# A change to a kernel

A Trainium2 kernel in Tile for eight cores. Each change is traced through the code before it is run; then its result is given, and at the end why.

## The inputs

From the reference program:

~~~python
D_MODEL = 1024
BATCH = 1
SEQ = 512
DEPTH = 1
MIX_WIDTH = D_MODEL
POOL_WIDTH = MIX_WIDTH // 2
SGU_WIDTH = MIX_WIDTH - POOL_WIDTH
POOL_WINDOWS = (2, 4, 8, 16)
N_POOL_GROUPS = len(POOL_WINDOWS)
POOL_GROUP_DIM = POOL_WIDTH // N_POOL_GROUPS
SGU_HEADS = 4
SGU_HEAD_DIM = SGU_WIDTH // SGU_HEADS
SGU_CHUNK = 128
IN_WIDTH = POOL_WIDTH + 2 * SGU_WIDTH
PEER_HEADS = 8
PEER_N_KEYS = 128
PEER_N_EXPERTS = PEER_N_KEYS * PEER_N_KEYS
PEER_D_QUERY = 256
PEER_D_HALF = PEER_D_QUERY // 2
PEER_TOPK = 16
PEER_TOKEN_BLOCK = 128
NORM_EPS = 1e-6
kernel_name = "hybrid_pool_sgu_peer_block"
_drawn_inputs = setup_float32
def setup_float32(seed: int = 0) -> dict:
    key = jax.random.key(0)
    ks = jax.random.split(key, 20)
    f32 = jnp.float32
    L = DEPTH
    def nrm(k, shape, scale):
        return jax.random.normal(k, shape, f32) * scale
    def gain(k, shape):
        return 1.0 + 0.02 * jax.random.normal(k, shape, f32)
    return {
        "x": jax.random.normal(ks[0], (BATCH, SEQ, D_MODEL), f32),
        "norm_mix": gain(ks[1], (L, D_MODEL)),
        "w_in": nrm(ks[2], (L, D_MODEL, IN_WIDTH), D_MODEL ** -0.5),
        "pool_w": nrm(ks[3], (L, N_POOL_GROUPS, POOL_GROUP_DIM, POOL_GROUP_DIM), POOL_GROUP_DIM ** -0.5),
        "pool_scale": gain(ks[4], (L, N_POOL_GROUPS, POOL_GROUP_DIM)),
        "sgu_ln_g": gain(ks[5], (L, SGU_HEADS, SGU_HEAD_DIM)),
        "sgu_ln_b": nrm(ks[6], (L, SGU_HEADS, SGU_HEAD_DIM), 0.02),
        "sgu_w": nrm(ks[7], (L, SGU_HEADS, SGU_CHUNK, SGU_CHUNK), SGU_CHUNK ** -0.5),
        "sgu_b": gain(ks[8], (L, SGU_HEADS, SGU_CHUNK)),
        "out_norm_pool": gain(ks[9], (L, POOL_WIDTH)),
        "out_norm_sgu": gain(ks[10], (L, SGU_WIDTH)),
        "w_out": nrm(ks[11], (L, MIX_WIDTH, D_MODEL), MIX_WIDTH ** -0.5),
        "norm_ffn": gain(ks[12], (L, D_MODEL)),
        "peer_wq": nrm(ks[13], (L, D_MODEL, PEER_HEADS * PEER_D_QUERY), D_MODEL ** -0.5),
        "peer_keys": nrm(ks[14], (L, 2, PEER_N_KEYS, PEER_D_HALF), PEER_D_HALF ** -0.5),
        "peer_u": nrm(ks[15], (L, PEER_N_EXPERTS, D_MODEL), D_MODEL ** -0.5),
        "peer_v": nrm(ks[16], (L, PEER_N_EXPERTS, D_MODEL), PEER_TOPK ** -0.5),
        "norm_final": gain(ks[17], (D_MODEL,)),
    }
def setup_float32(seed=0):
    import zlib
    import numpy as np
    out = dict(_drawn_inputs(seed))
    spreads = {}
    factors = {'norm_mix': 2.708,
     'pool_scale': 13.423,
     'sgu_ln_g': 32.23,
     'sgu_ln_b': 31.297,
     'sgu_b': 24.341,
     'out_norm_pool': 13.339,
     'out_norm_sgu': 12.338,
     'norm_ffn': 14.993,
     'norm_final': 8.3}
    for name, (base, spread) in spreads.items():
        noise = np.random.default_rng([zlib.crc32(name.encode()), seed]).standard_normal(out[name].shape)
        drawn = base * np.exp(spread * noise) if base else spread * noise
        out[name] = __import__('jax').numpy.asarray(drawn.astype(out[name].dtype))
    for name, factor in factors.items():
        out[name] = (out[name] * factor).astype(out[name].dtype)
    return out
def setup_inputs():
    return {k: jnp.asarray(v).astype(jnp.bfloat16) for k, v in setup_float32(0).items()}
~~~

## The kernel

This version passes the check below.

~~~python
import contextlib
import numpy as np
import ml_dtypes
import concourse.bass as bass
from concourse import mybir
from concourse.replica_groups import get_hbm_peer
F = mybir.ActivationFunctionType
A = mybir.AluOpType
BF = mybir.dt.bfloat16
F32 = mybir.dt.float32
I32 = mybir.dt.int32
GROUPS = [list(range(8))]
EPS = 1e-6
CH = ("core_a", "core_b", "hbm")
WINS = (2, 4, 8, 16)
def input_shard_spec():
    pair = {nm: (None, "hbm", None) for nm in ("sgu_ln_g", "sgu_ln_b", "pool_scale", "sgu_b")}
    return {
        "peer_u": (None, CH, None),
        "peer_v": (None, CH, None),
        "peer_wq": (None, None, CH),
        "sgu_w": (None, "hbm", None, None),
        "pool_w": (None, "hbm", None, None),
        "out_norm_pool": (None, "hbm"),
        "out_norm_sgu": (None, "hbm"),
        **pair,
    }
def _tables():
    tab = np.zeros((8, 128, 768), np.float32)
    for c in range(8):
        start = c // 2 * 128
        tok = [(c % 2 * 64 + i) % 128 for i in range(128)]
        at = {t: i for i, t in enumerate(tok)}
        for i, t in enumerate(tok):
            for g in range(2):
                w = WINS[c % 2 * 2 + g]
                cnt = min(start + t + 1, w)
                for back in range(cnt):
                    if t >= back:
                        tab[c, at[t - back], g * 128 + i] += 1.0 / cnt
                    else:
                        tab[c, 16 + t - back, 512 + g * 128 + i] += 1.0 / cnt
                tab[c, i, g * 128 + i] -= 1.0
            for k, q in enumerate(tok):
                tab[c, k, 256 + i] = q <= t
            tab[c, t, 384 + i] = 1.0
    return tab.reshape(8 * 128, 768).astype(ml_dtypes.bfloat16)
def _statics():
    st = np.zeros((128, 323), np.float32)
    st[:, 0:128] = np.eye(128)
    for p in range(128):
        if p < 64:
            st[p, 128 + p // 4 * 4:128 + p // 4 * 4 + 4] = 1.0 / 1024
        st[p, 192 + 3 + 4 * (p % 16)] = 1.0
        st[p, 259 + p % 64] = 1.0
    return st.astype(ml_dtypes.bfloat16)
class InOrder:
    def __init__(self, engine, keep):
        self.engine, self.keep = engine, keep
    def __getattr__(self, name):
        call = getattr(self.engine, name)
        def run(*args, **kwargs):
            inst = call(*args, **kwargs)
            self.keep(inst)
            return inst
        return run
def kernel(tc, ins, outs):
    nc = tc.nc
    out = outs[0]
    x = ins["x"][0]
    tab_d = nc.inline_tensor(_tables(), name="tab")
    st_d = nc.inline_tensor(_statics(), name="stat")
    x1_d = nc.dram_tensor("x1_d", [64, 1024], F32)
    def behind(a, b):
        tc.add_manual_dep(a.ins, b.ins.name, mybir.DependencyInfo(mybir.DependencyClass.NoSync, mybir.DependencyReason.SCHED_ONLY), reason="queue order")
    last = {}
    def seq(queue, first, end=None):
        if queue in last:
            behind(first, last[queue])
        last[queue] = end or first
    pe = InOrder(nc.tensor, lambda inst: seq("PE", inst))
    dve = InOrder(nc.vector, lambda inst: seq("DVE", inst))
    act_e = InOrder(nc.scalar, lambda inst: seq("ACT", inst))
    def after(dma, inst):
        tc.add_manual_dep(dma.ins, inst.ins.name, mybir.DependencyInfo(mybir.DependencyClass.Sync, mybir.DependencyReason.DATA), reason="load order")
    with contextlib.ExitStack() as es:
        cp = es.enter_context(tc.sbuf_pool(name="cp", bufs=1))
        wk = es.enter_context(tc.sbuf_pool(name="wk", bufs=2))
        big = es.enter_context(tc.sbuf_pool(name="big", bufs=8))
        pp = es.enter_context(tc.psum_pool(name="pp", bufs=2))
        stat = cp.tile([128, 323], BF, name="stat")
        nc.scalar.dma_start(out=stat[:], in_=st_d[:, :])
        ident = stat[:, 0:128]
        vec0 = cp.tile([8, 128], BF, name="vec0")
        nc.sync.dma_start(out=vec0[:], in_=ins["norm_mix"][0].rearrange("(k p) -> k p", p=128))
        pid = nc.sync.partition_id()
        own0 = pid * 64
        xc = wk.tile([128, 1024], BF, name="xc", tag="t2")
        nc.sync.dma_start(out=xc[0:64, :], in_=x[bass.ds(own0, 64), :])
        wi = ins["w_in"][0].rearrange("(k p) n -> p k n", p=128)
        w_vp = big.tile([128, 2, 8, 256], BF, name="w_vp", tag="b8")
        w_v, w_p = w_vp[:, 0], w_vp[:, 1]
        w_u = big.tile([128, 8, 256], BF, name="w_u", tag="b8")
        apid = nc.scalar.partition_id()
        nc.scalar.dma_start(out=xc[64:128, :], in_=x[bass.ds(((apid // 2) * 2 + (apid + 1) % 2) * 64, 64), :])
        h256 = (pid % 2) * 256
        nc.sync.dma_start(out=w_v[:, 0:4, :], in_=wi[:, 0:4, bass.ds(h256 + 1024, 256)])
        xh = wk.tile([16, 1024], BF, name="xh", tag="t2")
        nc.scalar.dma_start(out=xh[:], in_=x[bass.ds(((apid // 2 + 3) % 4) * 128 + 112, 16), :])
        nc.scalar.dma_start(out=w_v[:, 4:8, :], in_=wi[:, 4:8, bass.ds((apid % 2) * 256 + 1024, 256)])
        nc.scalar.preload_act_table(F.Gelu)
        nc.sync.dma_start(out=w_p[:], in_=wi[:, :, bass.ds(h256, 256)])
        tab = cp.tile([128, 768], BF, name="tab")
        nc.sync.dma_start(out=tab[:], in_=tab_d[bass.ds(pid * 128, 128), :])
        ws = cp.tile([128, 2, 2, 64], BF, name="ws")
        wsv = ins["sgu_w"][0].rearrange("h t s -> t h s")
        for a in range(2):
            nc.sync.dma_start(out=ws[:, :, a, :], in_=wsv[:, :, bass.ds(((pid + a) % 2) * 64, 64)])
        nc.sync.dma_start(out=w_u[:], in_=wi[:, :, bass.ds(h256 + 512, 256)])
        wpool = cp.tile([128, 2, 128], BF, name="wpool")
        nc.sync.dma_start(out=wpool[:], in_=ins["pool_w"][0].rearrange("g c d -> c g d"))
        w_o = big.tile([128, 4, 1024], BF, name="w_o", tag="b8")
        wo = ins["w_out"][0].rearrange("(k p) n -> p k n", p=128)
        for i in range(2):
            nc.sync.dma_start(out=w_o[:, 2 * i:2 * i + 2, :], in_=wo[:, bass.ds((pid % 2) * 2 + 4 * i, 2), :])
        vecf = cp.tile([8, 128], BF, name="vecf")
        nc.sync.dma_start(out=vecf[:], in_=ins["norm_ffn"][0].rearrange("(k p) -> k p", p=128))
        xr2 = cp.tile([128, 512], BF, name="xr2")
        for n in range(2):
            nc.sync.dma_start(out=xr2[64 * n:64 * n + 64, :], in_=x[bass.ds(own0, 64), n * 512:(n + 1) * 512])
        wq = wk.tile([128, 8, 256], BF, name="wq", tag="t4", bufs=1)
        keys = cp.tile([128, 2, 128], BF, name="keys")
        nc.sync.dma_start(out=wq[:], in_=ins["peer_wq"][0].rearrange("(k p) n -> p k n", p=128))
        nc.sync.dma_start(out=keys[:], in_=ins["peer_keys"][0].rearrange("p k d -> k p d"))
        VO = {}
        vecs = cp.tile([12, 128], BF, name="vecs")
        o = 0
        for nm, n in (("sgu_ln_g", 2), ("sgu_ln_b", 2), ("pool_scale", 2), ("out_norm_pool", 2), ("out_norm_sgu", 2), ("sgu_b", 2)):
            VO[nm] = o
            src = ins[nm][0]
            if len(src.shape) == 1:
                src = src.rearrange("(k p) -> k p", p=128)
            nc.gpsimd.dma_start(out=vecs[o:o + n, :], in_=src)
            o += n
        NV = o
        uv = ins["peer_u"][0].rearrange("(a b) d -> b a d", b=128)
        vv = ins["peer_v"][0].rearrange("(a b) d -> b a d", b=128)
        uT = cp.tile([128, 16, 8, 128], BF, name="uT")
        u_nat = [big.tile([128, 4, 1024], BF, name=f"u_nat{i}", tag="b8") for i in range(4)]
        v_sb = []
        def load_u(i, lo=0, hi=4):
            return nc.sync.dma_start(out=u_nat[i][:, lo:hi], in_=uv[:, 4 * i + lo:4 * i + hi, :])
        def load_v(i):
            t = big.tile([128, 4, 1024], BF, name=f"v_sb{i}", tag="b8")
            v_sb.append(t)
            return nc.sync.dma_start(out=t[:], in_=vv[:, 4 * i:4 * i + 4, :])
        ones = cp.tile([128, 128], BF, name="ones")
        nc.vector.memset(ones[:], 1.0)
        onesf = cp.tile([128, 128], F32, name="onesf")
        nc.vector.memset(onesf[:], 0.5)
        twin = cp.tile([128, 2, 64], F32, name="twin")
        nc.gpsimd.tensor_scalar(twin[:], stat[:, 259:323].unsqueeze(1).to_broadcast([128, 2, 64]), 1.0 / 1024, None, op0=A.mult)
        eye = cp.tile([128, 128], F32, name="eye")
        nc.gpsimd.tensor_copy(eye[:], ident)
        mhalf = cp.tile([128, 8], F32, name="mhalf")
        nc.vector.memset(mhalf[:], -0.5)
        iota_k = cp.tile([128, 128], I32, name="iota_k")
        nc.gpsimd.iota(iota_k[:], [[1, 128]], channel_multiplier=0)
        def rstd(dst, ss, scale, rows, eng=nc.vector):
            tmp = wk.tile([128, 8], F32, name="rs_t")
            n = ss.shape[-1]
            eng.tensor_scalar(tmp[0:rows, 0:n], ss, scale, EPS, op0=A.mult, op1=A.add)
            return nc.gpsimd.tensor_tensor(dst, tmp[0:rows, 0:n], mhalf[0:rows, 0:n], op=A.pow)
        def gain(nm, n):
            return gains[:, VO[nm]:VO[nm] + n]
        def per_part(g, n):
            return g.unsqueeze(2).to_broadcast([128, g.shape[-1], n])
        def spin(n):
            idle = pp.tile([128, 512], F32, name="idle", tag="tp")
            for _ in range(n):
                pe.matmul(idle[:], lhsT=ones[:], rhs=ones[:].unsqueeze(1).to_broadcast([128, 4, 128]), start=True, stop=True)
        spin(8)
        pv0 = pp.tile([128, 8], BF, name="pv0", tag="tp")
        pe.transpose(pv0[:], vec0[:], ident[0:8, 0:8])
        g_mix = cp.tile([128, 8], F32, name="g_mix")
        dve.tensor_copy(g_mix[:], pv0[:])
        eps_t = cp.tile([128, 1], F32, name="eps_t")
        nc.gpsimd.memset(eps_t[:], EPS)
        ssx = cp.tile([128, 2], F32, name="ssx")
        ivx = cp.tile([128, 2], F32, name="ivx")
        sqx = wk.tile([128, 1024], BF, name="sqx", tag="sq")
        act_e.activation(sqx[:], xc[:], F.Square, accum_out=ssx[:, 0:1])
        sqh = wk.tile([16, 1024], BF, name="sqh", tag="sq")
        act_e.activation(sqh[:], xh[:], F.Square, accum_out=ssx[0:16, 1:2])
        pt = pp.tile([128, 8, 128], BF, name="pt", tag="tp")
        pth = pp.tile([128, 8, 16], BF, name="pth", tag="g")
        hv = cp.tile([128, 8, 128], BF, name="hv")
        hh = cp.tile([128, 8, 16], BF, name="hh")
        for k in range(8):
            pe.transpose(pt[:, k, :], xc[:, k * 128:(k + 1) * 128], ident)
        for k in range(8):
            pe.transpose(pth[:, k, :], xh[:, k * 128:(k + 1) * 128], ident[0:16, 0:16])
        spin(2)
        for j in range(2):
            ks = slice(4 * j, 4 * j + 4)
            dve.tensor_tensor(hv[:, ks], pt[:, ks], per_part(g_mix[:, ks], 128), op=A.mult)
        rstd(ivx[:, 0:1], ssx[:, 0:1], 1.0 / 1024, 128, dve)
        dve.tensor_tensor(hh[:], pth[:], per_part(g_mix[:], 16), op=A.mult)
        rstd(ivx[0:16, 1:2], ssx[0:16, 1:2], 1.0 / 1024, 16, dve)
        def swap(cc, sem, dst, src):
            for arm in tc.SwitchCoreId([mybir.EngineType.Pool], n=128):
                peer = get_hbm_peer(arm.pa)
                assert peer.peer_dma_mask == 0xFFFF
                cc.remote_dma(dst, src, remote_sem=sem, pid=peer.peer_pid, routing_id=peer.peer_routing_id, dma_engine_mask=peer.peer_dma_mask)
            cc.wait_inc(sem, 16, acquire=[dst])
        pz = pp.tile([128, 256], F32, name="pz", tag="mm", bufs=4)
        for k in range(8):
            pe.matmul(pz[:], lhsT=hv[:, k, :], rhs=w_v[:, k, :], start=k == 0, stop=k == 7)
        gv = wk.tile([128, 2, 128], F32, name="gv", bufs=1)
        act_e.activation(gv[:].rearrange("p h c -> p (h c)"), pz[:], F.Gelu, scale=ivx[:, 0:1])
        pz2 = pp.tile([128, 256], F32, name="pz2", tag="mm", bufs=4)
        for k in range(8):
            pe.matmul(pz2[:], lhsT=hv[:, k, :], rhs=w_p[:, k, :], start=k == 0, stop=k == 7)
        pzh = pp.tile([16, 256], F32, name="pzh", tag="g")
        for k in range(8):
            pe.matmul(pzh[:], lhsT=hh[:, k, :], rhs=w_p[:, k, :], start=k == 0, stop=k == 7)
        p_sb = wk.tile([128, 256], BF, name="p_sb", bufs=1)
        act_e.activation(p_sb[:], pz2[:], F.Copy, scale=ivx[:, 0:1])
        ph_sb = wk.tile([16, 256], BF, name="ph_sb", bufs=1)
        act_e.activation(ph_sb[:], pzh[:], F.Copy, scale=ivx[0:16, 1:2])
        st = wk.tile([128, 2, nc.vector.BN_STATS_DIM], F32, name="st", bufs=1)
        ag = wk.tile([128, 2, nc.vector.BN_AGGR_DIM], F32, name="ag", bufs=1)
        for h in range(2):
            dve.bn_stats(st[:, h, :], gv[:, h, :])
        for h in range(2):
            dve.bn_aggr(ag[:, h, :], st[:, h, :])
        riv = wk.tile([128, 2], F32, name="riv", bufs=1)
        rstd(riv[:], ag[:, :, 1], 1.0, 128, dve)
        pv = pp.tile([128, NV], BF, name="pv", tag="tp")
        pe.transpose(pv[:], vecs[0:NV, :], ident[0:NV, 0:NV])
        pw = pp.tile([128, 2, 128], BF, name="pw", tag="tp")
        for h in range(2):
            pe.transpose(pw[:, h, :], ws[:, h].rearrange("t a s -> t (a s)"), tab[:, 384:512])
        gains = cp.tile([128, NV], F32, name="gains")
        dve.tensor_copy(gains[:], pv[:])
        wsT = cp.tile([128, 2, 128], BF, name="wsT")
        dve.tensor_tensor(wsT[:], pw[:], tab[:, 256:384].unsqueeze(1).to_broadcast([128, 2, 128]), op=A.mult)
        bsb = cp.tile([128, 2], BF, name="bsb")
        dve.tensor_copy(bsb[:], gain("sgu_b", 2))
        gp = cp.tile([128, 2], F32, name="gp")
        dve.tensor_tensor(gp[:], gain("pool_scale", 2), gain("out_norm_pool", 2), op=A.mult)
        pd = pp.tile([128, 2, 128], F32, name="pd", tag="mm", bufs=4)
        for g in range(2):
            pe.matmul(pd[:, g, :], lhsT=p_sb[:, g * 128:(g + 1) * 128], rhs=tab[:, g * 128:(g + 1) * 128], start=True, stop=False)
            pe.matmul(pd[:, g, :], lhsT=ph_sb[:, g * 128:(g + 1) * 128], rhs=tab[0:16, 512 + g * 128:640 + g * 128], start=False, stop=True)
        dT = wk.tile([128, 2, 128], BF, name="dT", bufs=1)
        act_e.copy(dT[:], pd[:])
        px = pp.tile([128, 2, 2, 128], F32, name="px", tag="mm", bufs=4)
        pe.matmul(px[:, 0], lhsT=ones[:], rhs=wsT[:], start=True, stop=True)
        for h in range(2):
            pe.matmul(px[:, 1, h], lhsT=bsb[:, h:h + 1].to_broadcast([128, 128]), rhs=tab[:, 384:512], start=True, stop=True)
        vn = wk.tile([128, 2, 128], BF, name="vn", bufs=1)
        for h in range(2):
            dve.tensor_scalar(vn[:, h, :], gv[:, h, :], ag[:, h, 0:1], riv[:, h:h + 1], op0=A.subtract, op1=A.mult)
        Xb = cp.tile([128, 2, 128], F32, name="Xb")
        dve.tensor_tensor(Xb[:], px[:, 0], per_part(gain("sgu_ln_b", 2), 128), op=A.mult)
        dve.tensor_tensor(Xb[:], Xb[:], px[:, 1], op=A.add)
        pu = pp.tile([128, 256], F32, name="pu", tag="mm", bufs=4)
        for k in range(8):
            pe.matmul(pu[:], lhsT=hv[:, k, :], rhs=w_u[:, k, :], start=k == 0, stop=k == 7)
        gu = wk.tile([128, 256], F32, name="gu", bufs=1)
        act_e.activation(gu[:], pu[:], F.Gelu, scale=ivx[:, 0:1])
        pa = pp.tile([128, 2, 128], F32, name="pa", tag="mm", bufs=4)
        for g in range(2):
            pe.matmul(pa[:, g, :], lhsT=wpool[:, g, :], rhs=dT[:, g, :], start=True, stop=True)
        pm = pp.tile([128, 2, 128], F32, name="pm", tag="mm", bufs=4)
        for h in range(2):
            pe.matmul(pm[:, h, :], lhsT=vn[:, h, :], rhs=wsT[:, h, :], start=True, stop=True)
        pgu = pp.tile([128, 2, 128], F32, name="pgu", tag="tp")
        for h in range(2):
            pe.transpose(pgu[:, h, :], gu[:, h * 128:(h + 1) * 128], eye[:])
        spin(3)
        mixT = cp.tile([128, 4, 128], BF, name="mixT")
        sqT = cp.tile([128, 4, 128], BF, name="sqT")
        ym = wk.tile([128, 2, 128], F32, name="ym", bufs=1)
        for h in range(2):
            dve.scalar_tensor_tensor(ym[:, h, :], pm[:, h, :], gain("sgu_ln_g", 2)[:, h:h + 1], Xb[:, h, :], op0=A.mult, op1=A.add)
        dve.tensor_tensor(mixT[:, 0:2, :], pa[:], per_part(gp[:], 128), op=A.mult)
        dve.tensor_tensor(ym[:], ym[:], pgu[:], op=A.mult)
        dve.tensor_tensor(mixT[:, 2:4, :], ym[:], per_part(gain("out_norm_sgu", 2), 128), op=A.mult)
        for g in range(2):
            act_e.activation(sqT[:, g, :], pa[:, g, :], F.Square, scale=gain("pool_scale", 2)[:, g:g + 1])
        act_e.activation(sqT[:, 2:4, :], ym[:], F.Square)
        rv = [cp.tile([128, 257], F32, name=f"rv{i}") for i in range(2)]
        sent = [cp.tile([128, 257], F32, name=f"sent{i}") for i in range(2)]
        ssr = cp.tile([128, 2], F32, name="ssr")
        ssr2 = cp.tile([128, 2], F32, name="ssr2")
        inv2 = cp.tile([128, 2], F32, name="inv2")
        def sum_sq(i):
            pss = pp.tile([128, 2], F32, name="pss", tag="g")
            for o in (1, 0):
                for n in range(2):
                    for g in range(2):
                        pe.matmul(pss[64 * n:64 * n + 64, o:o + 1], lhsT=sqT[:, 2 * i + g, 64 * o:64 * o + 64], rhs=ones[:, 0:1], start=g == 0, stop=g == 1)
            dve.tensor_copy(sent[i][:, 256:257], pss[:, 1:2])
            dve.tensor_scalar(ssr[:, i:i + 1], pss[:, 0:1], 1.0 / 512, EPS, op0=A.mult, op1=A.add)
        def close_sum(i):
            dve.scalar_tensor_tensor(ssr2[:, i:i + 1], rv[i][:, 256:257], 1.0 / 512, ssr[:, i:i + 1], op0=A.mult, op1=A.add)
            if i == 0:
                nc.gpsimd.tensor_tensor(inv2[:, i:i + 1], ssr2[:, i:i + 1], mhalf[:, 0:1], op=A.pow)
            else:
                act_e.activation(ssr2[:, i:i + 1], ssr2[:, i:i + 1], F.Sqrt)
                dve.reciprocal(inv2[:, i:i + 1], ssr2[:, i:i + 1])
        def project(i, o):
            po = pp.tile([128, 512], F32, name="po", tag="mm", bufs=4)
            for n in range(2):
                for g in range(2):
                    pe.matmul(po[64 * n:64 * n + 64, :], lhsT=mixT[:, 2 * i + g, 64 * o:64 * o + 64], rhs=w_o[:, 2 * i + g, n * 512:(n + 1) * 512], start=g == 0, stop=o == 1 and g == 1)
            return po
        def add_other(po, i):
            pe.matmul(po[:], lhsT=ident, rhs=rv[i][:, 0:256].bitcast(BF), start=False, stop=True)
        x1 = wk.tile([128, 512], F32, name="x1", bufs=1)
        hall = cp.tile([128, 8, 8, 64], BF, name="hall")
        with tc.collective(replica_groups=GROUPS, shared_outs=[rv[0][:], rv[1][:], hall[:]], sems=3) as cc:
            sum_sq(0)
            po = project(0, 1)
            act_e.copy(sent[0][:, 0:256].bitcast(BF), po[:])
            swap(cc, cc.sems[0], rv[0][:], sent[0][:])
            sum_sq(1)
            po = project(1, 1)
            gate = nc.scalar.copy(sent[1][:, 0:256].bitcast(BF), po[:])
            seq("ACT", gate)
            swap(cc, cc.sems[1], rv[1][:], sent[1][:])
            seq("ACT", nc.scalar.preload_act_table(F.Sqrt))
            pp1 = project(0, 0)
            pvf = pp.tile([128, 8], BF, name="pvf", tag="g")
            pe.transpose(pvf[:], vecf[:], ident[0:8, 0:8])
            g_ffn = cp.tile([128, 8], F32, name="g_ffn")
            dve.tensor_copy(g_ffn[:], pvf[:])
            ps1 = project(1, 0)
            add_other(pp1, 0)
            add_other(ps1, 1)
            spin(6)
            close_sum(0)
            dve.scalar_tensor_tensor(x1[:], pp1[:], inv2[:, 0:1], xr2[:], op0=A.mult, op1=A.add)
            close_sum(1)
            dve.scalar_tensor_tensor(x1[:], ps1[:], inv2[:, 1:2], x1[:], op0=A.mult, op1=A.add)
            after(load_u(0), gate)
            sqn = wk.tile([128, 1024], BF, name="sqn", tag="sq")
            ssn = cp.tile([128, 1], F32, name="ssn")
            act_e.activation(sqn[:, 0:512], x1[:], F.Square, accum_out=ssn[:])
            px1 = pp.tile([128, 4, 2, 64], F32, name="px1", tag="tp")
            for k in range(4):
                pe.transpose(px1[:, k].rearrange("p n t -> p (n t)"), x1[:, k * 128:(k + 1) * 128], eye[:])
            x1g = wk.tile([128, 8, 64], F32, name="x1g", tag="h")
            dve.tensor_tensor(x1g[:].rearrange("p (n k) t -> p k n t", n=2), px1[:], g_ffn[:].rearrange("p (n k) -> p k n", n=2).unsqueeze(3).to_broadcast([128, 4, 2, 64]), op=A.mult)
            spin(1)
            pn2 = pp.tile([128, 1], F32, name="pn2", tag="g")
            pe.matmul(pn2[:], lhsT=twin[:].rearrange("p n t -> p (n t)"), rhs=ssn[:], start=True, stop=True)
            rms_n = cp.tile([128, 1], F32, name="rms_n")
            act_e.activation(rms_n[:], pn2[:], F.Sqrt, bias=eps_t[:])
            dve.reciprocal(rms_n[:], rms_n[:])
            dgs = cp.tile([128, 64], F32, name="dgs")
            dve.tensor_scalar(dgs[:], stat[:, 259:323], rms_n[:], None, op0=A.mult)
            spin(3)
            ivn = pp.tile([128, 64], F32, name="ivn", tag="g")
            pe.matmul(ivn[:], lhsT=onesf[:], rhs=dgs[:], start=True, stop=True)
            h2T = cp.tile([128, 8, 64], BF, name="h2T")
            h2T_op = dve.tensor_tensor(h2T[:], x1g[:], ivn[:].unsqueeze(1).to_broadcast([128, 8, 64]), op=A.mult)
            mark = cp.tile([1, 1], F32, name="mark")
            recv = cc.sems[2]
            n = cc.remote_dma_broadcast_einops(hall[:], h2T[:], remote_sem=recv, repeat="R p k t -> S p R k t")
            cc.wait_inc(recv, n, acquire=[hall[:]])
            marked = nc.gpsimd.memset(mark[:], 0.0)
            behind(marked, cc.last_trigger)
        pk = pp.tile([128, 2, 128], BF, name="pk", tag="g")
        pw_ = []
        for p in range(2):
            pe.transpose(pk[:, p, :], keys[:, p, :], ident)
        keysT = cp.tile([128, 2, 128], BF, name="keysT")
        seq("ACT", nc.scalar.copy(keysT[:], pk[:]))
        wqT = []
        for p in range(2):
            pt = pp.tile([128, 8, 128], BF, name="ptw", tag="tp")
            for k in range(8):
                pe.transpose(pt[:, k, :], wq[:, k, p * 128:(p + 1) * 128], ident)
            wqT.append(wk.tile([128, 8, 128], BF, name="wqT"))
            if p == 0:
                act_e.copy(wqT[p][:], pt[:])
            else:
                dve.tensor_copy(wqT[p][:], pt[:])
        wqk = cp.tile([128, 8, 2, 128], BF, name="wqk")
        for p in range(2):
            for j in range(2):
                pq = pp.tile([128, 4, 128], F32, name="pq", tag="mm", bufs=4)
                for k in range(4):
                    m = nc.tensor.matmul(pq[:, k, :], lhsT=wqT[p][:, 4 * j + k, :], rhs=keysT[:, p, :], start=True, stop=True)
                    if k % 3 == 0:
                        seq("PE", m)
                seq("ACT", nc.scalar.copy(wqk[:, 4 * j:4 * j + 4, p, :], pq[:]))
        def u_transposes(e):
            pt = pp.tile([128, 8, 128], BF, name="ptu", tag="tp")
            for k in range(8):
                m = nc.tensor.transpose(pt[:, k, :], u_nat[e // 4][:, e % 4, k * 128:(k + 1) * 128], ident)
                if k % 7 == 0:
                    seq("PE", m)
            if e % 2 == 0 or e >= 4:
                seq("ACT", nc.scalar.copy(uT[:, e], pt[:]))
            else:
                seq("DVE", nc.vector.tensor_copy(uT[:, e], pt[:]))
        act = cp.tile([128, 16, 4, 8, 16], BF, name="act")
        def expert_block(e):
            pa_ = pp.tile([128, 512], F32, name="pa_", tag="mm", bufs=4)
            for k in range(8):
                m = nc.tensor.matmul(pa_[:], lhsT=uT[:, e, k, :], rhs=hall[:, :, k, :], start=k == 0, stop=k == 7)
                if k % 7 == 0:
                    seq("PE", m)
            seq("ACT", nc.scalar.activation(act[:, e].rearrange("p i r t -> p r i t"), pa_[:].rearrange("p (r i t) -> p r i t", r=8, i=4), F.Gelu))
        for e in range(2):
            u_transposes(e)
        seq("ACT", nc.scalar.preload_act_table(F.Gelu))
        sk = cp.tile([128, 4, 2, 128], I32, name="sk")
        first_q = None
        for tt in range(4):
            ht = wk.tile([128, 8, 2, 64], BF, name="ht", tag="h")
            nc.vector.tensor_copy(ht[:], hall[:, 2 * tt:2 * tt + 2].rearrange("p r k t -> p k r t"))
            psc = pp.tile([128, 2, 128], F32, name="psc", tag="mm", bufs=4)
            for k in range(8):
                m = nc.tensor.matmul(psc[:], lhsT=ht[:, k].rearrange("p r t -> p (r t)"), rhs=wqk[:, k], start=k == 0, stop=k == 7)
                first_q = first_q or m
                if k % 7 == 0:
                    seq("PE", m)
            nc.vector.scalar_tensor_tensor(sk[:, tt], psc[:].bitcast(I32), -128, iota_k[:].unsqueeze(1).to_broadcast([128, 2, 128]), op0=A.bitwise_and, op1=A.bitwise_or)
        for i in (1, 2, 3):
            after(load_u(i), marked)
        for n in range(2):
            after(nc.sync.dma_start(out=x1_d[:, n * 512:(n + 1) * 512], in_=x1[64 * n:64 * n + 64, :]), first_q)
        for i in (0, 1, 2):
            after(load_v(i), first_q)
        xr = cp.tile([64, 4, 256], F32, name="xr")
        nc.sync.dma_start(out=xr[:], in_=x1_d[:, :].rearrange("(i t) (c f) -> (t c) i f", i=4, c=4))
        nf = cp.tile([64, 256], BF, name="nf")
        nc.sync.dma_start(out=nf[:], in_=ins["norm_final"].rearrange("(o c f) -> o c f", o=1, c=4).to_broadcast([16, 4, 256]))
        blk = cp.tile([64, 64], F32, name="blk")
        nc.gpsimd.tensor_copy(blk[:], stat[0:64, 128:192])
        u_transposes(2)
        expert_block(0)
        u_transposes(3)
        expert_block(1)
        u_transposes(4)
        u_transposes(5)
        expert_block(2)
        u_transposes(6)
        V = cp.tile([128, 4, 2, 16], F32, name="V")
        for tt in range(4):
            for p in range(2):
                row = sk[:, tt, p, :].bitcast(F32)
                nc.vector.max(V[:, tt, p, 0:8], row)
                rep = wk.tile([128, 128], F32, name="rep", bufs=3)
                nc.vector.match_replace(rep[:], V[:, tt, p, 0:8], row, -3.0e38)
                nc.vector.max(V[:, tt, p, 8:16], rep[:])
        GR = ((0, 1, 0, 16), (1, 3, 16, 8), (4, 4, 40, 3), (8, 8, 52, 1))
        NC_ = 60
        mneg = wk.tile([128, 4], F32, name="mneg", bufs=1)
        nc.vector.tensor_tensor(mneg[:], V[:, :, 0, 0], V[:, :, 1, 0], op=A.add)
        v1c = wk.tile([128, 4, 16], F32, name="v1c", bufs=1)
        nc.vector.tensor_tensor(v1c[:], V[:, :, 0, :], mneg[:].unsqueeze(2).to_broadcast([128, 4, 16]), op=A.subtract)
        Vi = V[:].bitcast(I32)
        ia = wk.tile([128, 4, 16], I32, name="ia", bufs=1)
        ib = wk.tile([128, 4, 16], I32, name="ib", bufs=1)
        nc.vector.tensor_scalar(ia[:], Vi[:, :, 0, :], 127, 7, op0=A.bitwise_and, op1=A.logical_shift_left)
        nc.vector.tensor_scalar(ib[:], Vi[:, :, 1, :], 127, None, op0=A.bitwise_and)
        cand = wk.tile([128, 4, NC_], F32, name="cand", bufs=1)
        code = wk.tile([128, 4, NC_], I32, name="code", bufs=1)
        for (i0, ni, o, nj) in GR:
            def grp(t, first):
                if first:
                    return t[:, :, i0:i0 + ni].unsqueeze(3).to_broadcast([128, 4, ni, nj])
                return t[:, :, 0:nj].unsqueeze(2).to_broadcast([128, 4, ni, nj])
            dst = cand[:, :, o:o + ni * nj].rearrange("p t (i j) -> p t i j", j=nj)
            nc.vector.tensor_tensor(dst, grp(v1c, True), grp(V[:, :, 1, :], False), op=A.add)
            dsc = code[:, :, o:o + ni * nj].rearrange("p t (i j) -> p t i j", j=nj)
            nc.vector.tensor_tensor(dsc, grp(ia, True), grp(ib, False), op=A.bitwise_or)
        ec = wk.tile([128, 4 * NC_], F32, name="ec", bufs=1)
        seq("ACT", nc.scalar.activation(ec[:], cand[:].rearrange("p t c -> p (t c)"), F.Exp))
        expert_block(3)
        u_transposes(7)
        u_transposes(8)
        expert_block(4)
        u_transposes(9)
        pkd = wk.tile([128, 4, NC_], I32, name="pkd", bufs=1)
        nc.vector.scalar_tensor_tensor(pkd[:].rearrange("p t c -> p (t c)"), ec[:].bitcast(I32), -16384,
                                       code[:].rearrange("p t c -> p (t c)"), op0=A.bitwise_and, op1=A.bitwise_or)
        P16 = wk.tile([128, 4, 16], F32, name="P16", bufs=1)
        for tt in range(4):
            row = pkd[:, tt, :].bitcast(F32)
            nc.vector.max(P16[:, tt, 0:8], row)
            rep = wk.tile([128, NC_], F32, name="rep2", bufs=3)
            nc.vector.match_replace(rep[:], P16[:, tt, 0:8], row, -1.0)
            nc.vector.max(P16[:, tt, 8:16], rep[:])
        Pi = P16[:].bitcast(I32)
        gi = wk.tile([128, 4, 16], I32, name="gi", bufs=1)
        nc.vector.tensor_scalar(gi[:], Pi, -16384, None, op0=A.bitwise_and)
        Z = wk.tile([128, 4], F32, name="Z", bufs=1)
        nc.vector.tensor_reduce(Z[:], gi[:].bitcast(F32), axis=mybir.AxisListType.X, op=A.add)
        rz = wk.tile([128, 4], F32, name="rz", bufs=1)
        nc.vector.reciprocal(rz[:], Z[:])
        ab = wk.tile([128, 2, 4, 16], I32, name="ab", bufs=1)
        nc.vector.tensor_scalar(ab[:, 0], Pi, 7, 127, op0=A.logical_shift_right, op1=A.bitwise_and)
        nc.vector.tensor_scalar(ab[:, 1], Pi, 127, None, op0=A.bitwise_and)
        rt = wk.tile([128, 4, 3, 16], BF, name="rt", bufs=1)
        nc.vector.tensor_copy(rt[:, :, 0:2, :].rearrange("p t v k -> p v t k"), ab[:])
        nc.vector.tensor_tensor(rt[:, :, 2, :], gi[:].bitcast(F32), rz[:].unsqueeze(2).to_broadcast([128, 4, 16]), op=A.mult)
        prt = pp.tile([48, 4, 128], BF, name="prt", tag="tp")
        for tt in range(4):
            seq("PE", nc.tensor.transpose(prt[:, tt, :], rt[:, tt].rearrange("p v k -> p (v k)"), ident))
        rT = cp.tile([48, 512], BF, name="rT")
        nc.vector.tensor_copy(rT[:], prt[:].rearrange("p t c -> p (t c)"))
        own = cp.tile([128, 3, 64], BF, name="own")
        with tc.collective(replica_groups=GROUPS, shared_outs=[own[:]], sems=1) as cc:
            (recv,) = cc.sems
            n = cc.remote_dma_broadcast_einops(own[:], rT[:], remote_sem=recv, rearrange="R (v k) (S t) -> S (R k) v t", sizes=dict(k=16))
            cc.wait_inc(recv, n, acquire=[own[:]])
        iota2 = cp.tile([128, 128, 16], BF, name="iota2")
        io = nc.gpsimd.iota(iota2[:], [[1, 128], [0, 16]], channel_multiplier=0, allow_small_or_imprecise_dtypes=True)
        after(io, h2T_op)
        RL = [big.tile([128, 2, 128, 16], BF, name=f"RL{j}", tag="b8") for j in range(2)]
        gr2 = [big.tile([128, 2, 8, 16, 16], BF, name=f"gr{j}", tag="b8") for j in range(2)]
        gr = [gr2[j // 2][:, j % 2] for j in range(4)]
        for e in range(5, 9):
            expert_block(e)
            u_transposes(e + 5)
        with tc.collective(replica_groups=GROUPS, shared_outs=[g[:] for g in gr2], sems=4) as cc:
            for j in range(4):
                rl = RL[j % 2]
                ov = own[:, :, 16 * j:16 * j + 16]
                seq("DVE", nc.vector.tensor_tensor(rl[:, 0], iota2[:], ov[:, 0].unsqueeze(1).to_broadcast([128, 128, 16]), op=A.is_equal))
                seq("DVE", nc.vector.tensor_tensor(rl[:, 1], iota2[:], ov[:, 1].unsqueeze(1).to_broadcast([128, 128, 16]), op=A.is_equal))
                seq("DVE", nc.vector.tensor_tensor(rl[:, 1], rl[:, 1], ov[:, 2].unsqueeze(1).to_broadcast([128, 128, 16]), op=A.mult))
                gs = wk.tile([128, 128, 16], BF, name="gs")
                for q in range(4):
                    pg = pp.tile([128, 4, 128], F32, name="pg", tag="g")
                    for t in range(4):
                        m = nc.tensor.matmul(pg[:, t, :], lhsT=rl[:, 1, :, 4 * q + t], rhs=rl[:, 0, :, 4 * q + t], start=True, stop=True)
                        if t % 3 == 0:
                            seq("PE", m)
                    ev = nc.scalar.copy(gs[:, :, 4 * q:4 * q + 4], pg[:].rearrange("p t a -> p a t"))
                    seq("ACT", ev)
                    if (j, q) == (1, 0):
                        after(load_v(3), ev)
                    if q % 2 == 1 and 2 * j + q // 2 < 7:
                        e = 9 + 2 * j + q // 2
                        if e < 11:
                            u_transposes(e + 5)
                        expert_block(e)
                n = cc.remote_dma_broadcast_einops(gr[j], gs[:], remote_sem=cc.sems[j], rearrange="R p (S a) t -> S p R a t")
                cc.wait_inc(cc.sems[j], n, acquire=[gr[j]])
        fin = [RL[i // 2][0:64, i % 2].rearrange("p (r x) t -> p r (x t)", r=8) for i in range(4)]
        pos2 = [wk.tile([128, 1024], BF, name=f"pos{i}", tag="t2") for i in range(2)]
        parts = [uT[0:64, 2 * i:2 * i + 2].rearrange("p e k (o c) -> p (e k o c)", o=1).rearrange("p (r f) -> p r f", r=8) for i in range(3)]
        parts3 = uT[:, 6].rearrange("p k c -> p (k c)")
        outv = out[0].rearrange("(r i t) (c f) -> i (t c) r f", r=8, i=4, c=4)
        seq("ACT", nc.scalar.preload_act_table(F.Sqrt))
        def tail(cc, i):
            if i < 3:
                y = wk.tile([64, 256], F32, name="y")
                dve.tensor_reduce(y[:], parts[i].rearrange("p r f -> p f r"), axis=mybir.AxisListType.X, op=A.add)
                dve.tensor_tensor(y[:], y[:], xr[:, i, :], op=A.add)
            else:
                y = pp.tile([64, 256], F32, name="py", tag="g")
                nc.tensor.matmul(y[:], lhsT=eye[0:64, 0:64], rhs=xr[:, i, :], start=True, stop=False)
                for c in range(4):
                    nc.tensor.matmul(y[:], lhsT=stat[:, 195 - c:259 - c], rhs=parts3[:, c * 256:(c + 1) * 256], start=False, stop=c == 3)
            sq = wk.tile([64, 256], BF, name="sqy")
            ss = wk.tile([64, 1], F32, name="ssy")
            nc.scalar.activation(sq[:], y[:], F.Square, accum_out=ss[:])
            pn = pp.tile([64, 1], F32, name="pn", tag="tp")
            m2 = nc.tensor.matmul(pn[:], lhsT=blk[:], rhs=ss[:], start=True, stop=True)
            rms = wk.tile([64, 1], F32, name="rms")
            nc.scalar.activation(rms[:], pn[:], F.Sqrt, bias=eps_t[0:64, :])
            yo = wk.tile([64, 256], BF, name="yo")
            dve.reciprocal(rms[:], rms[:])
            dve.scalar_tensor_tensor(yo[:], y[:], rms[:], nf[:], op0=A.mult, op1=A.mult)
            n = cc.remote_dma_broadcast_einops(fin[i], yo[:], remote_sem=cc.sems[5 + i], repeat="R p f -> S p R f")
            cc.wait_inc(cc.sems[5 + i], n, acquire=[fin[i]])
            nc.sync.dma_start(out=outv[i], in_=fin[i])
            return m2
        def send(cc, sem, dst, src, pattern, **kw):
            n = cc.remote_dma_broadcast_einops(dst, src, remote_sem=sem, rearrange=pattern, **kw)
            cc.wait_inc(sem, n, acquire=[dst])
        with tc.collective(replica_groups=GROUPS, shared_outs=parts + [parts3] + [t[:] for t in RL], sems=9) as cc:
            for i in range(4):
                for e in range(16):
                    a_ = act[:, e, i]
                    dve.tensor_tensor(a_, a_, gr[i][:, :, e, :], op=A.mult)
                pos = pos2[i % 2]
                for n in range(2):
                    pv_ = pp.tile([128, 512], F32, name="pv_", tag="mm", bufs=4)
                    for e in range(16):
                        mv = nc.tensor.matmul(pv_[:], lhsT=act[:, e, i].rearrange("p r t -> p (r t)"), rhs=v_sb[e // 4][:, e % 4, n * 512:(n + 1) * 512], start=e == 0, stop=e == 15)
                        if i and (n, e) == (1, 8):
                            behind(mv, pn_mm)
                    cs = slice(n * 512, (n + 1) * 512)
                    if (i, n) == (3, 1):
                        nc.scalar.copy(pos[:, 512:768], pv_[:, 0:256])
                        dve.tensor_copy(pos[:, 768:1024], pv_[:, 256:512])
                    else:
                        nc.scalar.copy(pos[:, cs], pv_[:])
                    if i and n == 0:
                        pn_mm = tail(cc, i - 1)
                    if i == 3:
                        send(cc, cc.sems[3 + n], parts3[:, cs], pos[:, cs], "R (S t) f -> S (R t) f")
                if i < 3:
                    send(cc, cc.sems[i], parts[i], pos[:], "R (S t) (c f) -> S (t c) R f", sizes=dict(c=4))
            tail(cc, 3)
~~~

## The check

Each version is built for the chip and then run in the instruction-level simulator with its race detector on. The run must end, and the outputs must be finite and agree with the reference within bounds. A version can fail by a data race, a semaphore race, a deadlock, NaN or inf, wrong values, a read of memory that it has not written, or a refusal by the build. The simulator fills memory that was never written with NaN and refuses most reads of bytes that still belong to an earlier tile. Tile gives a tile its slot at its first write; tiles of one tag take their slots in the order in which the code first writes them, while other ready work may be reordered; a deadlock over slots is found when the kernel is built.

## Change 1, to the kernel above

~~~diff
--- before.py
+++ after.py
@@ -123,11 +123,13 @@
         wo = ins["w_out"][0].rearrange("(k p) n -> p k n", p=128)
         for i in range(2):
             nc.sync.dma_start(out=w_o[:, 2 * i:2 * i + 2, :], in_=wo[:, bass.ds((pid % 2) * 2 + 4 * i, 2), :])
-        vecf = cp.tile([8, 128], BF, name="vecf")
-        nc.sync.dma_start(out=vecf[:], in_=ins["norm_ffn"][0].rearrange("(k p) -> k p", p=128))
+        vecf = cp.tile([128, 64], BF, name="vecf")
+        nc.gpsimd.memset(vecf[:], 0.0)
+        nc.sync.dma_start(out=vecf[:].rearrange("(q m) y -> q m y", q=4)[:, 0:4, :], in_=ins["norm_ffn"][0].rearrange("(q m y) -> q m y", q=4, m=4))
         xr2 = cp.tile([128, 512], BF, name="xr2")
         for n in range(2):
-            nc.sync.dma_start(out=xr2[64 * n:64 * n + 64, :], in_=x[bass.ds(own0, 64), n * 512:(n + 1) * 512])
+            for k in range(2):
+                nc.sync.dma_start(out=xr2[64 * n:64 * n + 64, 256 * k:256 * k + 256].rearrange("t (q y) -> t q y", q=4), in_=x[bass.ds(own0, 64), :].rearrange("t (q m y) -> m t q y", q=4, m=4)[2 * n + k])
         wq = wk.tile([128, 8, 256], BF, name="wq", tag="t4", bufs=1)
         keys = cp.tile([128, 2, 128], BF, name="keys")
         nc.sync.dma_start(out=wq[:], in_=ins["peer_wq"][0].rearrange("(k p) n -> p k n", p=128))
@@ -143,13 +145,15 @@
             nc.gpsimd.dma_start(out=vecs[o:o + n, :], in_=src)
             o += n
         NV = o
-        uv = ins["peer_u"][0].rearrange("(a b) d -> b a d", b=128)
+        uv = ins["peer_u"][0].rearrange("(r j) (q c) -> q j r c", j=32, q=4)
         vv = ins["peer_v"][0].rearrange("(a b) d -> b a d", b=128)
-        uT = cp.tile([128, 16, 8, 128], BF, name="uT")
+        uT = cp.tile([128, 16, 4, 128], F32, name="uT")
         u_nat = [big.tile([128, 4, 1024], BF, name=f"u_nat{i}", tag="b8") for i in range(4)]
         v_sb = []
         def load_u(i, lo=0, hi=4):
-            return nc.sync.dma_start(out=u_nat[i][:, lo:hi], in_=uv[:, 4 * i + lo:4 * i + hi, :])
+            for q in range(4):
+                dma = nc.sync.dma_start(out=u_nat[i][32 * q:32 * q + 32, lo:hi].rearrange("j a (b c) -> j (a b) c", b=4), in_=uv[q, :, 16 * i + 4 * lo:16 * i + 4 * hi])
+            return dma
         def load_v(i):
             t = big.tile([128, 4, 1024], BF, name=f"v_sb{i}", tag="b8")
             v_sb.append(t)
@@ -315,7 +319,7 @@
             po = pp.tile([128, 512], F32, name="po", tag="mm", bufs=4)
             for n in range(2):
                 for g in range(2):
-                    pe.matmul(po[64 * n:64 * n + 64, :], lhsT=mixT[:, 2 * i + g, 64 * o:64 * o + 64], rhs=w_o[:, 2 * i + g, n * 512:(n + 1) * 512], start=g == 0, stop=o == 1 and g == 1)
+                    pe.matmul(po[64 * n:64 * n + 64, :].rearrange("t (k q y) -> t k q y", k=2, q=4), lhsT=mixT[:, 2 * i + g, 64 * o:64 * o + 64], rhs=w_o[:, 2 * i + g, :].rearrange("p (q n k y) -> p n k q y", q=4, n=2, k=2)[:, n], start=g == 0, stop=o == 1 and g == 1)
             return po
         def add_other(po, i):
             pe.matmul(po[:], lhsT=ident, rhs=rv[i][:, 0:256].bitcast(BF), start=False, stop=True)
@@ -333,10 +337,9 @@
             swap(cc, cc.sems[1], rv[1][:], sent[1][:])
             seq("ACT", nc.scalar.preload_act_table(F.Sqrt))
             pp1 = project(0, 0)
-            pvf = pp.tile([128, 8], BF, name="pvf", tag="g")
-            pe.transpose(pvf[:], vecf[:], ident[0:8, 0:8])
-            g_ffn = cp.tile([128, 8], F32, name="g_ffn")
-            dve.tensor_copy(g_ffn[:], pvf[:])
+            gf = cp.tile([128, 32], F32, name="gf")
+            dve.transpose(out=gf[:], in_=vecf[:].bitcast(F32))
+            g_ffn = gf[:, 0:4].bitcast(BF)
             ps1 = project(1, 0)
             add_other(pp1, 0)
             add_other(ps1, 1)
@@ -351,9 +354,9 @@
             act_e.activation(sqn[:, 0:512], x1[:], F.Square, accum_out=ssn[:])
             px1 = pp.tile([128, 4, 2, 64], F32, name="px1", tag="tp")
             for k in range(4):
-                pe.transpose(px1[:, k].rearrange("p n t -> p (n t)"), x1[:, k * 128:(k + 1) * 128], eye[:])
+                pe.transpose(px1[:, k].rearrange("p n t -> p (n t)"), x1[:].rearrange("p (k c s) -> p k s c", k=2, s=2)[:, k // 2, k % 2], eye[:])
             x1g = wk.tile([128, 8, 64], F32, name="x1g", tag="h")
-            dve.tensor_tensor(x1g[:].rearrange("p (n k) t -> p k n t", n=2), px1[:], g_ffn[:].rearrange("p (n k) -> p k n", n=2).unsqueeze(3).to_broadcast([128, 4, 2, 64]), op=A.mult)
+            dve.tensor_tensor(x1g[:].rearrange("p (n k) t -> p k n t", n=2), px1[:], g_ffn.rearrange("p (n k) -> p k n", n=2).unsqueeze(3).to_broadcast([128, 4, 2, 64]), op=A.mult)
             spin(1)
             pn2 = pp.tile([128, 1], F32, name="pn2", tag="g")
             pe.matmul(pn2[:], lhsT=twin[:].rearrange("p n t -> p (n t)"), rhs=ssn[:], start=True, stop=True)
@@ -384,35 +387,25 @@
             pt = pp.tile([128, 8, 128], BF, name="ptw", tag="tp")
             for k in range(8):
                 pe.transpose(pt[:, k, :], wq[:, k, p * 128:(p + 1) * 128], ident)
-            wqT.append(wk.tile([128, 8, 128], BF, name="wqT"))
-            if p == 0:
-                act_e.copy(wqT[p][:], pt[:])
-            else:
-                dve.tensor_copy(wqT[p][:], pt[:])
+            wqT.append(wk.tile([128, 4, 256], BF, name="wqT"))
+            (act_e.copy if p == 0 else dve.tensor_copy)(
+                wqT[p][:].rearrange("c m (q y) -> c q m y", q=4), pt[:].rearrange("c a b -> c (a b)").rearrange("c (q m y) -> c q m y", q=4, m=4))
         wqk = cp.tile([128, 8, 2, 128], BF, name="wqk")
         for p in range(2):
             for j in range(2):
                 pq = pp.tile([128, 4, 128], F32, name="pq", tag="mm", bufs=4)
                 for k in range(4):
-                    m = nc.tensor.matmul(pq[:, k, :], lhsT=wqT[p][:, 4 * j + k, :], rhs=keysT[:, p, :], start=True, stop=True)
+                    m = nc.tensor.matmul(pq[:, k, :], lhsT=wqT[p][:, 2 * j + k // 2].rearrange("c (x s) -> c s x", s=2)[:, k % 2], rhs=keysT[:, p, :], start=True, stop=True)
                     if k % 3 == 0:
                         seq("PE", m)
                 seq("ACT", nc.scalar.copy(wqk[:, 4 * j:4 * j + 4, p, :], pq[:]))
         def u_transposes(e):
-            pt = pp.tile([128, 8, 128], BF, name="ptu", tag="tp")
-            for k in range(8):
-                m = nc.tensor.transpose(pt[:, k, :], u_nat[e // 4][:, e % 4, k * 128:(k + 1) * 128], ident)
-                if k % 7 == 0:
-                    seq("PE", m)
-            if e % 2 == 0 or e >= 4:
-                seq("ACT", nc.scalar.copy(uT[:, e], pt[:]))
-            else:
-                seq("DVE", nc.vector.tensor_copy(uT[:, e], pt[:]))
+            seq("DVE", nc.vector.transpose(out=uT[:, e].rearrange("p m (b j) -> p b m j", b=4), in_=u_nat[e // 4][:, e % 4, :].bitcast(F32).rearrange("p (b m i) -> p b m i", b=4, m=4)))
         act = cp.tile([128, 16, 4, 8, 16], BF, name="act")
         def expert_block(e):
             pa_ = pp.tile([128, 512], F32, name="pa_", tag="mm", bufs=4)
             for k in range(8):
-                m = nc.tensor.matmul(pa_[:], lhsT=uT[:, e, k, :], rhs=hall[:, :, k, :], start=k == 0, stop=k == 7)
+                m = nc.tensor.matmul(pa_[:], lhsT=uT[:, e, k // 2, :].bitcast(BF).rearrange("p (c s) -> p s c", s=2)[:, k % 2], rhs=hall[:, :, k, :], start=k == 0, stop=k == 7)
                 if k % 7 == 0:
                     seq("PE", m)
             seq("ACT", nc.scalar.activation(act[:, e].rearrange("p i r t -> p r i t"), pa_[:].rearrange("p (r i t) -> p r i t", r=8, i=4), F.Gelu))
@@ -434,7 +427,8 @@
         for i in (1, 2, 3):
             after(load_u(i), marked)
         for n in range(2):
-            after(nc.sync.dma_start(out=x1_d[:, n * 512:(n + 1) * 512], in_=x1[64 * n:64 * n + 64, :]), first_q)
+            for k in range(2):
+                after(nc.sync.dma_start(out=x1_d[:, :].rearrange("t (q m y) -> m t q y", q=4, m=4)[2 * n + k], in_=x1[64 * n:64 * n + 64, 256 * k:256 * k + 256].rearrange("t (q y) -> t q y", q=4)), first_q)
         for i in (0, 1, 2):
             after(load_v(i), first_q)
         xr = cp.tile([64, 4, 256], F32, name="xr")
@@ -444,13 +438,9 @@
         blk = cp.tile([64, 64], F32, name="blk")
         nc.gpsimd.tensor_copy(blk[:], stat[0:64, 128:192])
         u_transposes(2)
-        expert_block(0)
         u_transposes(3)
-        expert_block(1)
-        u_transposes(4)
-        u_transposes(5)
-        expert_block(2)
-        u_transposes(6)
+        for e in range(3):
+            expert_block(e)
         V = cp.tile([128, 4, 2, 16], F32, name="V")
         for tt in range(4):
             for p in range(2):
@@ -483,11 +473,10 @@
             nc.vector.tensor_tensor(dsc, grp(ia, True), grp(ib, False), op=A.bitwise_or)
         ec = wk.tile([128, 4 * NC_], F32, name="ec", bufs=1)
         seq("ACT", nc.scalar.activation(ec[:], cand[:].rearrange("p t c -> p (t c)"), F.Exp))
-        expert_block(3)
-        u_transposes(7)
-        u_transposes(8)
-        expert_block(4)
-        u_transposes(9)
+        for e in range(4, 8):
+            u_transposes(e)
+        for e in range(3, 6):
+            expert_block(e)
         pkd = wk.tile([128, 4, NC_], I32, name="pkd", bufs=1)
         nc.vector.scalar_tensor_tensor(pkd[:].rearrange("p t c -> p (t c)"), ec[:].bitcast(I32), -16384,
                                        code[:].rearrange("p t c -> p (t c)"), op0=A.bitwise_and, op1=A.bitwise_or)
@@ -527,9 +516,10 @@
         RL = [big.tile([128, 2, 128, 16], BF, name=f"RL{j}", tag="b8") for j in range(2)]
         gr2 = [big.tile([128, 2, 8, 16, 16], BF, name=f"gr{j}", tag="b8") for j in range(2)]
         gr = [gr2[j // 2][:, j % 2] for j in range(4)]
-        for e in range(5, 9):
+        for e in range(8, 11):
+            u_transposes(e)
+        for e in range(6, 9):
             expert_block(e)
-            u_transposes(e + 5)
         with tc.collective(replica_groups=GROUPS, shared_outs=[g[:] for g in gr2], sems=4) as cc:
             for j in range(4):
                 rl = RL[j % 2]
@@ -537,6 +527,9 @@
                 seq("DVE", nc.vector.tensor_tensor(rl[:, 0], iota2[:], ov[:, 0].unsqueeze(1).to_broadcast([128, 128, 16]), op=A.is_equal))
                 seq("DVE", nc.vector.tensor_tensor(rl[:, 1], iota2[:], ov[:, 1].unsqueeze(1).to_broadcast([128, 128, 16]), op=A.is_equal))
                 seq("DVE", nc.vector.tensor_tensor(rl[:, 1], rl[:, 1], ov[:, 2].unsqueeze(1).to_broadcast([128, 128, 16]), op=A.mult))
+                if j < 2:
+                    for e in range(11 + 3 * j, 14 + 2 * j):
+                        u_transposes(e)
                 gs = wk.tile([128, 128, 16], BF, name="gs")
                 for q in range(4):
                     pg = pp.tile([128, 4, 128], F32, name="pg", tag="g")
@@ -550,15 +543,13 @@
                         after(load_v(3), ev)
                     if q % 2 == 1 and 2 * j + q // 2 < 7:
                         e = 9 + 2 * j + q // 2
-                        if e < 11:
-                            u_transposes(e + 5)
                         expert_block(e)
                 n = cc.remote_dma_broadcast_einops(gr[j], gs[:], remote_sem=cc.sems[j], rearrange="R p (S a) t -> S p R a t")
                 cc.wait_inc(cc.sems[j], n, acquire=[gr[j]])
         fin = [RL[i // 2][0:64, i % 2].rearrange("p (r x) t -> p r (x t)", r=8) for i in range(4)]
         pos2 = [wk.tile([128, 1024], BF, name=f"pos{i}", tag="t2") for i in range(2)]
-        parts = [uT[0:64, 2 * i:2 * i + 2].rearrange("p e k (o c) -> p (e k o c)", o=1).rearrange("p (r f) -> p r f", r=8) for i in range(3)]
-        parts3 = uT[:, 6].rearrange("p k c -> p (k c)")
+        parts = [uT[0:64, 2 * i:2 * i + 2].rearrange("p e m c -> p (e m c)").bitcast(BF).rearrange("p (r f) -> p r f", r=8) for i in range(3)]
+        parts3 = uT[:, 6].rearrange("p m c -> p (m c)").bitcast(BF)
         outv = out[0].rearrange("(r i t) (c f) -> i (t c) r f", r=8, i=4, c=4)
         seq("ACT", nc.scalar.preload_act_table(F.Sqrt))
         def tail(cc, i):
~~~

### Trace

1. Hunks in order.
 - `vecf` becomes [128, 64], memset, then loaded by a DMA on partitions 32q+m.
 - `xr2` is loaded by four DMAs in a permuted column order.
 - `uv`, `load_u` and `uT` (now F32 [128,16,4,128]) change layout; each load is four DMAs.
 - `project` permutes the columns of `w_o`.
 - `g_ffn` comes from a VectorE transpose instead of PE and PSUM tag "g".
 - `px1` reads x1 at stride 2.
 - `wqT` is [128,4,256] and is read at stride 2.
 - `u_transposes` moves from PE, PSUM "tp" and an evacuation to VectorE.
 - `expert_block` reads bitcast pairs.
 - The x1_d stores are permuted.
 - The order of transposes and expert blocks changes; `parts` and `parts3` are bitcast.

2. `load_u`. `uv[q, j, r, c]` is u[32r+j, 256q+c]. For i=0, a=0, r runs over b=0..3; for i=3, a=3, r=60+b. So partition 32q+j, slot e, column 256b+c holds u[128e+32b+j, 256q+c]. Shapes: the destination is [32, 16, 256] and the source slice is [32, 16, 256]. All 128 partitions are written.

3. `u_transposes`. The fp32 view is 512 words, (b m i) = 4·4·32. VectorE transposes 32x32 blocks independently, as the Trainium skill says of its transpose. So uT[32q+i, e, m, 32b+j] is the pair u[128e+32b+j, 256q+64m+2i+s]. The output view `p b m j` has the same 4·4·32 shape, with a 32-word run innermost. `expert_block` takes m=k//2, s=k%2, c=32b+j, giving feature 256q+64m+2i+s on partition 32q+i and expert 128e+c in column c. The old code also put expert 128e+c there. Both operands are in SBUF and 4 bytes wide, so no PSUM write rule applies.

4. Does hall carry the same feature order? `project` writes po[64n+t, 256k+64q+y] from column 256q+128n+64k+y, so m=2n+k. `xr2` reads index m=2n+k of the (q m y) view: the same. The peer's half in `rv` uses the same layout. `px1` k=0 reads even columns 0..254, k=3 reads odd columns 257..511; column 256(k//2)+2(32q+i)+k%2 has feature 256q+64(2n+k//2)+2i+k%2. K=4n+k=2m+s. This agrees with step 3.

5. `wqT`. pt flat is d=128k+p; viewed as (q m y), 4·4·64 = 1024. wqT[c,m,64q+y] read with (x s), x=32q+i, gives feature 256q+64m+2i+s, with m=2j+k//2 and K=4j+k. Check K=7: j=1, k=3, m=3, s=1. Same order. The x1_d stores write index m=2n+k back at (q m y), so the natural order is restored before `xr` reads it.

6. `g_ffn`. Rows 32q+m of vecf hold norm_ffn[256q+64m+y]; the transpose gives gf[32q+i, m] as the pair 2i, 2i+1, and `gf[:, 0:4].bitcast(BF)` has eight columns K=2m+s: correct if the DMA lands there. The other 28 rows of each quadrant are covered by the memset, so no read of unwritten bytes. Bitcast zeros and finite bf16 pairs are finite words.

7. Does that DMA land there? Its destination is `vecf[:].rearrange("(q m) y -> q m y", q=4)[:, 0:4, :]`: dim 0 steps 32 partitions, dim 1 steps one partition. The Trainium skill's DMA page warns that such an SBUF-side pattern builds and runs, yet the DGE takes the partition from dim 0 only, so on the chip m=1..3 would go past the 128-byte row in partitions 0, 32, 64, 96. That is a statement about silicon. The check's run is the simulator; if it follows the flat pattern, the bytes arrive as meant, and the printed lines do not show otherwise. If it follows the chip, the gains of m=1..3 stay zero and neighbouring bytes are hit. This place stays open.

8. `load_u` returns only the last of four DMAs, so `after(load_u(i), marked)` gates one in four. Are the others unsafe? The gate was a schedule choice; u_nat slots have no earlier tenant (w_vp, w_u, w_o, four u_nat and v_sb0 make 8). Tile orders each transpose behind all DMAs it overlaps. Early traffic is only time.

9. Slots of "b8". v_sb1 and v_sb2 take the slots of w_vp and w_u. Then gr, RL and v_sb3 need five: w_o, u_nat0..3. With gr0, gr1 taken first, RL0 gets u_nat1 (last reader e=7, already issued), RL1 gets u_nat2 (last reader e=11, in j=0 ahead of RL1 in the VectorE order), v_sb3 gets u_nat3 (last reader e=15, in j=1 after the RL1 writes, none of which need v_sb3). If RL0 comes first, RL1 gets an earlier slot. No cycle in either.

10. Coverage. Transposes: 0,1; 2,3; 4..7; 8..10; j=0 gives range(11,14), j=1 range(14,16). Blocks 0..2, 3..5, 6..8, then 9..15; j=0 uses 9, 10, j=1 uses 11, 12, j=3 uses 15. Each block follows its transpose in the `seq` chains; block 11 follows transpose 11 of j=0. No PE-to-VectorE inversion.

11. `parts[i]`: two e of 512 words are 2048 bf16, 8·256. `parts3`: 512 words are 1024 bf16. uT stays 2048 bytes per e. The `tail` code reads the same shapes; overwrites wait for the matmuls on uT by Tile's tracking.

12. Weighing. The permutation is consistent everywhere, and slots and orders close. The riskiest access is the vecf DMA of step 7; a secondary risk is a builder rule on the fp32 VectorE transpose with a four-dim pattern, on which the Trainium skill does not say. For a pass, the line that closes the layout is `g_ffn = gf[:, 0:4].bitcast(BF)` under flat addressing. If it fails, wrong values from the gains are most likely. The forecast is a pass with moderate confidence.

Verdict before the run: it passes the check (chance of passing: 64 in 100).

### Result

The version read memory that it had not written, or went out of bounds.

~~~text
concourse.bass_interp.WorkerFailure: Worker process crashed during simulation: 1 (exit code 1), 2 (exit code 1), 3 (exit code 1), 4 (exit code 1), 5 (exit code 1), 6 (exit code 1), 7 (exit code 1), 8 (exit code 1)
Worker 1 raised ValueError: vecf_136: access pattern [[2048, 4], [1, 256]] at element offset 0, with 2-byte elements, spans bytes [0, 512) of each partition, counted from the tensor's first byte there, but the tensor's bytes there are [0, 128). On trn2 a run past the end does not wrap into the next partition: it lands on whatever is allocated after the tensor in the same one. Keep the access inside the tensor, or allocate one tensor that covers the whole range
(The other workers' errors are in this exception's `raised`, and on stderr.)
~~~

## Trying a fix

Step 7 found this destination. In `vecf_136`, 2048 elements are 32 rows of 64, and the 256 elements are m=0..3 run on as one row: 512 bytes against 128. The repair must put partitions in dim 0, one DMA per q.

~~~diff
--- before.py
+++ after.py
@@ -126,5 +126,6 @@
         vecf = cp.tile([128, 64], BF, name="vecf")
         nc.gpsimd.memset(vecf[:], 0.0)
-        nc.sync.dma_start(out=vecf[:].rearrange("(q m) y -> q m y", q=4)[:, 0:4, :], in_=ins["norm_ffn"][0].rearrange("(q m y) -> q m y", q=4, m=4))
+        for q in range(4):
+            nc.sync.dma_start(out=vecf[32 * q:32 * q + 4, :], in_=ins["norm_ffn"][0].rearrange("(q m y) -> q m y", q=4, m=4)[q])
         xr2 = cp.tile([128, 512], BF, name="xr2")
         for n in range(2):
~~~

Each DMA now writes four partitions from 32q, 64 elements each, so it stays within the 128-byte row and puts gain 256q+64m+y where the transpose expects it. The memset still precedes all four. The other changed SBUF destinations keep partitions in dim 0. The remaining risk is a later fault that the crash hid, in the fp32 block transposes, the slots or the order of queues; a pass is more likely. Chance of passing: 80 in 100.

The patched version passed the check.

The pass confirms the cause: with one DMA per q, all 16 gain rows land as the transpose expects, and no later fault was hidden; the patched version was not run on a chip. The patch cures the fault and keeps the whole change. It gives up only the single transfer, now four DMAs on `nc.sync`. None of the other loads that the change rewrites has an SBUF destination that steps partitions after dim 0.

## Why change 1 failed

The deciding rule stands in the Trainium skill's DMA page and in the message: the partition comes from dim 0 only, and a run past the row's end does not wrap. Before the change `vecf` was [8, 128], loaded with its eight partitions in dim 0. The skill gives the harm as measured on trn2: such a DMA builds, runs and writes what follows the tensor in that partition.

The trace in hindsight. Step 7 found the exact line, quoted the skill's rule and even the 128-byte row, then left the place open: "if it follows the flat pattern, the bytes arrive as meant". That the simulator might address flatly was assumed, with no support on the page. The shape alone gave the overrun, and by the rule that step 7 quoted the zero gains would follow on the chip too.

Step 12 then named this as the riskiest access and still forecast a pass, closing it with "under flat addressing", the very reading that the skill rejects. Its fallback, wrong values, was not the failure either: the simulator stopped at the access.

The rest of the argument fared better. Steps 3 to 5 on the feature order and step 9 on the slots hold, and the patched version passed with those lines unchanged. Step 6 correctly made the gains conditional on this DMA.

To carry over. When a change rearranges an SBUF tile's partition axis into two dims for a DMA, write out the [step, count] pairs and compare the bytes of all dims after dim 0 with the tile's row in one partition.
